# A change to a kernel

A Trainium2 kernel in Tile. Each change is traced through the code before it is run; then its result is given, and at the end why.

## The inputs

From the reference program:

~~~python
D_MODEL = 1024
BATCH = 1
SEQ = 2048
DEPTH = 1
CHUNK = 64
BAND_PREV = 8
BAND = (BAND_PREV + 1) * CHUNK
REL_CLIP = 256
N_REL = REL_CLIP + CHUNK
W_A = D_MODEL // 2
HEAD_A = 64
H_A = W_A // HEAD_A
W_B = D_MODEL // 2
HEAD_B = 64
H_B = W_B // HEAD_B
DECAY_LORA = 64
A_LORA = 64
GATE_LORA = 128
D_FF = 4 * D_MODEL
ATT_COLS = 3 * W_A
RWKV_COLS = 3 * W_B + DECAY_LORA + A_LORA + GATE_LORA
GATE_COLS = 2 * D_MODEL
IN_COLS = ATT_COLS + RWKV_COLS + GATE_COLS
RMS_EPS = 1e-6
GN_EPS = HEAD_B * 1e-5
NEG_INF = -1e30
kernel_name = "chunked_attn_rwkv7_gated_hybrid"
_drawn_inputs = setup_inputs
def setup_inputs(seed: int = 0) -> dict:
    key = jax.random.key(seed)
    ks = jax.random.split(key, 24)
    L = DEPTH
    def nrm(k, shape, scale):
        return jax.random.normal(k, shape, jnp.float32) * scale
    return {
        "x": nrm(ks[0], (BATCH, SEQ, D_MODEL), 1.0),
        "pre_mix_g": 1.0 + nrm(ks[1], (L, D_MODEL), 0.05),
        "w_in": nrm(ks[2], (L, D_MODEL, IN_COLS), D_MODEL ** -0.5),
        "gate_bias": nrm(ks[3], (L, GATE_COLS), 0.1),
        "rel_bias": nrm(ks[4], (L, H_A, N_REL), 0.5),
        "shift_mu": jax.random.uniform(ks[5], (L, RWKV_COLS), jnp.float32),
        "w0": jax.random.uniform(ks[6], (L, W_B), jnp.float32, -5.0, 0.5),
        "w2": nrm(ks[7], (L, DECAY_LORA, W_B), 0.1),
        "a0": nrm(ks[8], (L, W_B), 0.1),
        "a2": nrm(ks[9], (L, A_LORA, W_B), A_LORA ** -0.5),
        "g2": nrm(ks[10], (L, GATE_LORA, W_B), GATE_LORA ** -0.5),
        "k_k": 0.85 + nrm(ks[11], (L, W_B), 0.05),
        "k_a": 1.0 + nrm(ks[12], (L, W_B), 0.05),
        "r_k": nrm(ks[13], (L, H_B, HEAD_B), 0.1),
        "ln_x_w": 1.0 + nrm(ks[14], (L, W_B), 0.05),
        "ln_x_b": nrm(ks[15], (L, W_B), 0.05),
        "proj_a": nrm(ks[16], (L, W_A, D_MODEL), W_A ** -0.5),
        "proj_b": nrm(ks[17], (L, W_B, D_MODEL), W_B ** -0.5),
        "w_out": nrm(ks[18], (L, D_MODEL, D_MODEL), D_MODEL ** -0.5),
        "post_mix_g": 1.0 + nrm(ks[19], (L, D_MODEL), 0.05),
        "pre_ffn_g": 1.0 + nrm(ks[20], (L, D_MODEL), 0.05),
        "w_up": nrm(ks[21], (L, D_MODEL, D_FF), D_MODEL ** -0.5),
        "w_down": nrm(ks[22], (L, D_FF, D_MODEL), D_FF ** -0.5),
        "post_ffn_g": 1.0 + nrm(ks[23], (L, D_MODEL), 0.05),
    }
def setup_inputs(seed=0):
    import zlib
    import numpy as np
    out = dict(_drawn_inputs(seed))
    spreads = {}
    factors = {}
    for name, (base, spread) in spreads.items():
        noise = np.random.default_rng([zlib.crc32(name.encode()), seed]).standard_normal(out[name].shape)
        drawn = base * np.exp(spread * noise) if base else spread * noise
        out[name] = __import__('jax').numpy.asarray(drawn.astype(out[name].dtype))
    for name, factor in factors.items():
        out[name] = (out[name] * factor).astype(out[name].dtype)
    return out
~~~

## The kernel

This version passes the check below. Parts that the changes do not touch are left out, as marked.

~~~python
import math
from contextlib import ExitStack
from itertools import chain
import concourse.bass as bass
import concourse.tile as tile
from concourse import mybir
from concourse.masks import make_identity
F32 = mybir.dt.float32
BF16 = mybir.dt.bfloat16
F32R = mybir.dt.float32r
AF = mybir.ActivationFunctionType
ALU = mybir.AluOpType
AX = mybir.AxisListType
PSUM = bass.MemoryType.PSUM
DRAM = bass.MemoryType.DRAM
P = 128
D = 1024
KB = D // P
FF = 4096
HW = 512
NP = 4
G = 512
GT = G // P
C = 64
# ... lines 25 to 51 left out
    "bk30": 474,
    "bo3": 474,
    "x0": 440,
    "z0": 48, "a0": 48, "ss0": 110, "v0": 110, "bk00": 131, "bk01": 131, "bo0": 131, "at0": 131, "A00": 146, "A01": 146,
    "z1": 146, "a1": 146, "ss1": 227, "v1": 227, "w0": 227, "bk10": 240, "bk11": 240, "bo1": 246, "at1": 240,
    "A10": 258, "A11": 258, "z2": 290, "a2": 290, "w1": 290,
    "ss2": 350, "v2": 350, "bk20": 384, "bk21": 384, "bo2": 390, "at2": 545, "A20": 396, "A21": 396,
    "z3": 404, "a3": 404, "w2": 545, "t10": 440, "ss3": 456, "v3": 474, "t20": 456, "ug0": 470, "ug1": 470,
    "at3": 600, "w3": 600,
    "yt10": 600, "yt11": 600, "t11": 626, "t21": 639, "ug2": 652, "ug3": 652,
}
BANKS = {
    **{f"bk{p}{h}": "r" for p in range(2) for h in range(2)}, "A01": "r", "A11": "r",
# ... lines 65 to 70 stand in the diff
GATE0 = 1536 + 1792
def advance(steps, n=None):
    while n is None or n > 0:
        if next(steps, steps) is steps:
            return
        n = n and n - 1
class Block:
    def __init__(self, tc, a, out):
        self.tc, self.nc, self.a, self.out = tc, tc.nc, a, out
        self.S = a["x"].shape[0]
        self.NG = self.S // G
    def load_raw(self, src, k, n):
        raw = self.wp.tile([P, k, n], F32, tag="raw", name="wraw")
        self.nc.sync.dma_start(raw, src)
        return raw
    def wsplit(self, src, tag, k, n, bufs=2, lower=None):
# ... lines 87 to 89 left out
        hi = w.tile([P, k, n], F32R, tag=tag + "h", bufs=bufs, name="whi")
        lo = w.tile([P, k, n], F32R, tag=tag + "l", bufs=bufs, name="wlo")
        self.split(hi, lo, raw, lower)
        return hi, lo
    def split(self, hi, lo, src, lower=None):
        high = self.high = self.nc.scalar.copy(hi, src)
        lower = lower or self.nc.vector
        self.low = lower.tensor_tensor(lo, src, hi.bitcast(F32), ALU.subtract).ins
        return high.ins
    def mm3(self, ps, terms, by_part=False):
        nc = self.nc
        n, last, mm = 0, 3 * len(terms) - 1, []
        pairs = [((lh, rh), (lh, rl), (ll, rh)) for lh, ll, rh, rl in terms]
        for l, r in chain(*(zip(*pairs) if by_part else pairs)):
            mm.append(nc.tensor.matmul(ps, l, r, start=n == 0, stop=n == last).ins)
            n += 1
        return mm
    def queue_behind(self, ins, first):
        info = mybir.DependencyInfo(mybir.DependencyClass.NoSync, mybir.DependencyReason.DATA)
        self.tc.add_manual_dep(ins, first.name, info, reason="order of TensorE's queue")
    def place(self, mm, n):
        self.places.append((mm.ins, n))
# ... lines 112 to 114 left out
    def bank_of(self, name):
        pool, tag = {"a": (self.pa, "a"), "r": (self.pr, "wus"), "y": (self.py, "y")}[BANKS.get(name, "a")]
        return lambda shape, label: pool.tile(shape, F32, tag=tag, name=label)
    def placed(self):
        for ins, n in self.places:
            self.queue_behind(ins, self.dl[n])
    def w_in(self, col):
        return self.a["w_in"][col // P].rearrange("p (k n) -> p k n", k=KB)
    def follow(self):
        for ins, done in zip((self.high.ins, self.low), self.emptied[-3] if len(self.emptied) > 2 else ()):
            if done is not None:
                self.queue_behind(ins, done.ins)
    def dense(self, col):
        first = bool(self.raws)
        wh, wl = self.wsplit(self.w_in(col), "w", KB, P, lower=self.nc.gpsimd if first else None)
        if first:
            n = 1 - len(self.raws)
            self.queue_behind(self.high.ins, self.highs[n])
        self.follow()
        ps = self.pd.tile([P, G], F32, tag="d", name="psd")
        terms = [(wh[:, k], wl[:, k], self.h[0][:, k], self.h[1][:, k]) for k in range(KB)]
        if first:
            pairs = [(u, h) for u, _, h, _ in terms] + [(v, h) for _, v, h, _ in terms] + [(u, l) for u, _, _, l in terms]
            self.mm = [
                self.nc.tensor.matmul(ps, l, r, start=n == 0, stop=n == len(pairs) - 1).ins
                for n, (l, r) in enumerate(pairs)
            ]
            self.queue_behind(self.mm[0], self.last_idle)
            if self.idle is not None:
                for i in range(BETWEEN):
                    self.queue_behind(self.mm[i + 1], self.idle(1, self.mm[i]))
                self.idle = None
        else:
            self.mm = self.mm3(ps, terms, True)
        self.dl += self.mm
        return ps
    def rstd(self, pool, ssq, scale, eps, post=None):
        nc = self.nc
        v = pool.tile([P, 1], F32, tag="rs_v", bufs=4, name="rs_v")
        v_ins = nc.gpsimd.tensor_scalar(v, ssq, scale, eps, ALU.mult, ALU.add)
        r = pool.tile([P, 1], F32, tag="rs_r", bufs=4, name="rs_r")
        r_ins = nc.gpsimd.tensor_tensor(r, v, self.nhalf[:, 0:1], ALU.pow)
        self.roots = v_ins.ins, r_ins.ins
        if post is not None:
            r2 = pool.tile([P, 1], F32, tag="rs_p", bufs=4, name="rs_p")
            nc.gpsimd.tensor_scalar(r2, r, post, None, ALU.mult)
            r = r2
        return r
    def gain(self, pool, src, name, bufs=1):
        t = pool.tile([P, D], F32, tag="gain", bufs=bufs, name=name)
        self.gained = self.nc.sync.dma_start(t, src[None, :].to_broadcast((P, D))).ins
        return t
    def constants(self, ctx, mixing):
        tc, nc, a = self.tc, self.nc, self.a
        keep = ctx.enter_context(tc.tile_pool(name="const", bufs=1))
        cp = mixing.enter_context(tc.tile_pool(name="mconst", bufs=1, side="right"))
        dp = ctx.enter_context(tc.tile_pool(name="scratch", bufs=1, space=DRAM))
        nrow = sum(n for _, n in ROWS)
        self.cst = cp.tile([P, nrow], F32, name="cst")
        nc.sync.dma_start(self.cst, a["cst"])
        off, at = {}, 0
# ... lines 176 to 179 left out
        self.ident = keep.tile([P, P], F32, name="ident")
        make_identity(nc, self.ident)
# ... lines 182 to 195 left out
        for h in range(2):
            nc.vector.tensor_copy(self.id64[h * C : h * C + C], self.ident[h * C : h * C + C, h * C : h * C + C])
        self.cmat = cp.tile([P, P], F32, name="cmat")
        nc.vector.scalar_tensor_tensor(
            self.cmat, self.bones.bitcast(F32), -1.0 / C, self.ident, op0=ALU.mult, op1=ALU.add
        )
        self.masks = cp.tile([P, 2, C], F32, name="masks")
        for t, op in ((self.masks[:, 1], ALU.is_gt), (self.masks[:, 0], ALU.is_ge)):
            nc.vector.memset(t, 1.0)
            for h in range(2):
                sl = t[h * C : h * C + C]
                nc.gpsimd.affine_select(
                    sl, sl, [[1, C]], op, 0.0, base=0, channel_multiplier=-1
# ... lines 209 to 214 left out
        self.st = [cp.tile([P, C], F32, name=f"st{p}") for p in range(NP)]
        for t in self.st:
# ... lines 217 to 220 left out
        with tc.tile_pool(name="setup", bufs=1, side="right") as sp:
            eye = sp.tile([2, 32, 16], F32, name="eye")
            nc.vector.memset(eye, 1.0)
            nc.gpsimd.affine_select(
                eye, eye, [[1, 32], [-2, 16]], ALU.is_equal, 0.0, base=0, channel_multiplier=-1
# ... lines 226 to 228 left out
            for x in ("w2", "a2"):
                raw2.append(sp.tile([P, HW], F32, name="raw2"+x))
                for h in range(2):
                    nc.sync.dma_start(raw2[-1][h * C : h * C + C], a[x])
            behind = lambda x: self.queue_behind(x.ins, self.last_low)
            for par in range(2):
                r = slice(par * C, par * C + C)
                nc.scalar.copy(self.wh[par], raw2[par])
                o = slice(C - par * C, P - par * C)
                nc.vector.memset(self.wl[par][o].bitcast(F32), 0.0)
                behind(nc.vector.tensor_tensor(
                    self.wl[par][r], raw2[par][r], self.wh[par][r].bitcast(F32), ALU.subtract
# ... lines 241 to 249 left out
        def derived(name, src, n, s1, s2=None):
            t = cp.tile([P, n], F32, name=name)
            if s2 is None:
                nc.vector.tensor_scalar(t, src, s1, None, ALU.mult)
            else:
                nc.vector.tensor_scalar(t, src, s1, s2, ALU.mult, ALU.add)
# ... lines 256 to 286 left out
    def alloc_h(self):
        hi = self.hp.tile([P, KB, G], F32R, tag="hh", name="hh")
        lo = self.hp.tile([P, KB, G], F32R, tag="hl", name="hl")
        return hi, lo
    def first_norm(self, sp, pt):
# ... lines 292 to 294 left out
        for t in range(GT):
            xs.append(sp.tile([P, D], F32, tag="x", bufs=GT, name="x"))
# ... lines 297 to 303 left out
        last = None
        def turn(n, behind=None):
            nonlocal last
            for i in range(n):
# ... lines 308 to 314 left out
                last = mm
# ... lines 316 to 324 left out
        first = self.scaled
# ... lines 326 to 332 left out
    def next_norm(self, g, sp, pt):
        pin, dma = self.tc.keep_in_program_order, self.nc.sync.dma_start
        xs = []
        def load(t):
            xs.append(sp.tile([P, D], F32, tag="x", bufs=2, name="x"))
# ... lines 338 to 381 left out
    def lower(self, ks, behind=None):
        hi, lo = self.h
# ... lines 384 to 391 left out
        ps = self.dense(RW0 + blk * P)
# ... lines 393 to 396 left out
        self.emptied.append((nc.scalar.activation(out, ps, AF.Copy, scale=self.omu[:, blk : blk + 1]), None))
# ... lines 398 to 402 left out
    def lora_wa(self, g):
        nc, lp = self.nc, self.lp
        rows = [slice(0, C), slice(C, P)]
# ... lines 406 to 408 left out
        self.lo = []
        for par in range(2):
# ... lines 411 to 416 left out
        ps = self.bank_of("za"[par] + str(p))([P, G], ("ps_z", "ps_a")[par])
# ... lines 418 to 430 left out
        nc.scalar.activation(lg, lg, AF.Tanh, scale=0.5)
# ... lines 432 to 434 left out
    def rwkv_pre(self, g, p, rp, NA, out, between):
        nc = self.nc
        pc = slice(p * P, (p + 1) * P)
        col = slice(p, p + 1)
# ... lines 439 to 466 left out
        nc.scalar.activation(Ei, cum, AF.Exp, scale=-1.0)
# ... lines 468 to 473 left out
        nc.scalar.activation(sq, k, AF.Square, scale=self.kk[:, col])
        pss = self.bank_of(f"ss{p}")([P, GT, 2], "ps_ss")
# ... lines 476 to 485 left out
        for par in range(2):
# ... lines 487 to 496 left out
        nc.scalar.activation(tk, ta, AF.Identity, scale=self.hka[:, col], bias=self.c1[:, col])
# ... lines 498 to 502 left out
        for par in range(2):
            rw = slice(par * C, par * C + C)
# ... lines 505 to 541 left out
        for h in range(2):
            cs = slice(h * 4, h * 4 + 4)
            pst = self.bank_of(f"bk{p}{h}")([P, 4, 2, C], "ps_bk")
# ... lines 545 to 559 left out
        for h in range(2):
            bank = self.bank_of(f"A{p}{h}")
            both = [bank([P, 4, P], "ps_A") for _ in range(2)]
            for j in range(4):
                c = h * 4 + j
                for par, psA in enumerate(both):
                    rw = slice(par * C, par * C + C)
# ... lines 567 to 579 left out
        for par in range(2):
# ... lines 581 to 614 left out
        for par in range(2):
# ... lines 616 to 618 left out
        for par in range(2):
            nc.gpsimd.tensor_copy(XT[par * C : par * C + 32, :, :, 0:32], XD[par * C : par * C + 32])
        self.X1, self.XT, self.Z = X1, XT, XZ[:, 1]
    def rwkv_blocks(self, Rs, b):
        nc, X1, XT = self.nc, self.X1, self.XT
        first, second = [], []
        Z = self.Z
        parts = [(slice(r, r + 32), slice(r + 32, r + C)) for r in (0, C)]
        ps = self.pa.tile([P, 2, NC, 32], F32, tag="a", name="ps_t1")
# ... lines 628 to 633 left out
        for lo, hi in parts:
            nc.scalar.copy(Z[hi], ps[hi])
        ps = self.pa.tile([P, 2, NC, 32], F32, tag="a", name="ps_t2")
# ... lines 637 to 643 left out
        for lo, hi in parts:
# ... lines 645 to 647 left out
    def rwkv_turn(self, p, AR):
        nc = self.nc
        rows = [slice(0, C), slice(C, P)]
        WA = self.xp.tile([P, NC, 2, C], F32, tag="WA", name="WA")
        ps = self.bank_of(f"at{p}")([P, 4, P], "ps_at")
# ... lines 653 to 656 left out
        for par in range(2):
# ... lines 658 to 660 left out
    def rwkv_values(self, p, R):
        nc = self.nc
        SV, BR, WA = (R[x] for x in ("SV", "BR", "WA"))
        rows = [slice(0, C), slice(C, P)]
        ps = self.bank_of(f"w{p}")([P, NC, C], "ps_w")
        for c in range(NC):
            for par in range(2):
                ow = rows[1 - par]
# ... lines 669 to 672 left out
    def rwkv_trans(self, b, Rs):
        nc, xp = self.nc, self.xp
        rows = [slice(0, C), slice(C, P)]
        halves = [slice(0, 4), slice(4, 8)]
        banks = ((self.pa, "a"), (self.pr, "wus"))
        for q, R in enumerate(Rs):
            XT, WA, SV = (R[x] for x in ("XT", "WA", "SV"))
            GT = R["GT"] = xp.tile([P, NC, C], F32, tag="GT", name="GT")
# ... lines 681 to 693 left out
        for q, R in enumerate(Rs):
            AR, SV, GT, BR = (R[x] for x in ("AR", "SV", "GT", "BR"))
            pool, tag = banks[q]
            TQ = R["TQ"] = xp.tile([P, NC, 2, C], F32, tag="TQ", name="TQ")
            for h, cs in enumerate(halves):
                ps = pool.tile([P, 4, 2, C], F32, tag=tag, name="ps_tq")
                for j in range(4):
                    c = h * 4 + j
                    for par in range(2):
                        nc.tensor.matmul(
                            ps[rows[par], j], GT[rows[par], c], BR[rows[par], c, par, 0:2], start=True, stop=True
                        )
                nc.vector.tensor_tensor(
                    TQ[:, cs, 0], ps[:, :, 0], self.id64[:, None, :].to_broadcast((P, 4, C)), ALU.add
                )
                nc.vector.tensor_tensor(TQ[:, cs, 1], ps[:, :, 1], AR[:, 0, cs], ALU.add)
            Y = R["Y"] = self.py.tile([P, NC, C], F32, tag="y", name="ps_y")
            for c in range(NC):
                for par in range(2):
                    nc.tensor.matmul(Y[rows[par], c], BR[:, c, par, 1], SV[:, c, par], start=c == 0, stop=False)
            S0 = R["S0"] = xp.tile([P, NC, C], F32, tag="GT", name="S0")
            ps = self.pa.tile([P, NC, C], F32, tag="a", name="ps_s0")
            for c in range(NC):
                for par in range(2):
                    nc.tensor.matmul(ps[rows[par], c], BR[:, c, par, 0], SV[:, c, par], start=True, stop=True)
            nc.vector.tensor_tensor(S0, ps, R["gC"][:, :, None].to_broadcast((P, NC, C)), ALU.mult)
            R["ST"] = xp.tile([P, NC - 1, C], F32, tag="ST", name="ST")
            yield
    def rwkv_chunk(self, p, c, R):
        nc = self.nc
        TQ, ST, Y = (R[x] for x in ("TQ", "ST", "Y"))
        S = self.st[p] if c == 0 else ST[:, c - 1]
        ps = self.pr.tile([P, C], F32, tag="wus", name="ps_st")
        rows = [slice(0, C), slice(C, P)]
        for r in rows:
            mm = nc.tensor.matmul(ps[r], TQ[r, c, 0], S[r], start=True, stop=True)
            if r.start == 0:
                self.pin(mm, f"st{p}{c}")
        for r in rows:
            nc.tensor.matmul(Y[r, c], TQ[r, c, 1], S[r], start=False, stop=c == NC - 1)
        nc.vector.scalar_tensor_tensor(
            ST[:, c] if c < NC - 1 else self.st[p], ps, R["gC"][:, c : c + 1], R["S0"][:, c],
            op0=ALU.mult, op1=ALU.add,
        )
    def rwkv_post(self, p, R):
        nc = self.nc
        pc = slice(p * P, (p + 1) * P)
        col = slice(p, p + 1)
# ... lines 742 to 745 left out
        nc.vector.tensor_reduce(var, yq, AX.X, ALU.add)
        nc.gpsimd.tensor_scalar(var, var, 1.0 / C, GN_EPS, ALU.mult, ALU.add)
# ... lines 748 to 750 left out
        nc.vector.tensor_tensor(yn, Y, rs[:, :, None].to_broadcast((P, NC, C)), ALU.mult)
# ... lines 752 to 756 left out
        for h in range(2):
            ps = self.pr.tile([C, 4, P], F32, tag="wus", name="ps_yt")
            for j in range(4):
                mm = nc.tensor.transpose(ps[:, j], yn[:, h * 4 + j], self.ident)
                if j == 0:
                    self.pin(mm, f"yt{p}{h}")
            cs = slice(h * 4, h * 4 + 4)
            nc.scalar.activation(
                yf3[0:C, cs], ps[:, :, 0:C], AF.Identity, scale=self.gw[0:C, col], bias=self.gb[0:C, col]
            )
            nc.scalar.activation(
                yf3[C:P, cs], ps[:, :, C:P], AF.Identity, scale=self.gwo[:, col], bias=self.gbo[:, col]
            )
        self.tc.keep_in_program_order(nc.vector.tensor_tensor(yf, yf, bv, ALU.add))
        ps = self.py.tile([P, G], F32, tag="y", name="ps_g")
        mm = self.mm3(ps, [(*(x[:, pc] for x in self.g2), *self.lg)])
        if f"g{p}" in PINS:
            self.places.append((mm[0], PINS[f"g{p}"]))
        nc.vector.tensor_tensor(yf, yf, ps, ALU.mult)
        nc.gpsimd.dma_start(self.yd[p], yf)
    def gate(self, i):
        nc = self.nc
        ps = self.dense(GATE0 + i * P)
        t = self.sp.tile([P, G], F32, tag="gate", bufs=2, name="gate")
        self.emptied.append((nc.scalar.activation(t, ps, AF.Tanh, scale=0.5, bias=self.hgb[:, i : i + 1]), None))
        nc.scalar.dma_start(self.gd[i], t)
    def phase_rwkv(self, g, quads):
        tc = self.tc
        with ExitStack() as ctx:
            def pool(name, bufs, **kw):
                return ctx.enter_context(tc.tile_pool(name=name, bufs=bufs, reuse_waits="tile", **kw))
            rp = pool("rw", 3)
# ... lines 789 to 793 left out
            self.pa = pool("rwpa", 2, space=PSUM)
            self.pr = pool("rwpr", 2, space=PSUM)
            self.py = pool("rwpy", 2, space=PSUM)
# ... lines 797 to 855 left out
            def load(b):
                sums.append(next(quads)(b))
# ... lines 858 to 872 left out
            load([self.tmp("cmb") for _ in range(4)])
            ops = chain(*sums)
            for i in range(19):
                advance(rec, 1)
                if i == 1:
                    load([self.tmp("cmb") for _ in range(4)])
# ... lines 879 to 886 left out
            advance(sums[-1], 2)
            gate()
            advance(sums[-1], 2)
            post = [self.rwkv_post(2 + q, nxt[q]) for q in range(2)]
            for p in post:
                advance(p, 1)
            gate(LAST)
            for p in post:
                advance(p)
            gate(2 * KB)
            self.placed()
    def recurrence(self, b, Rs):
        for c in range(NC):
            for q in range(2):
                self.rwkv_chunk(2 * b + q, c, Rs[q])
            yield
    def att_pair(self, g, p, beside):
        nc, ap = self.nc, self.ap
        rows = [slice(0, C), slice(C, P)]
        first, lastg = g == 0, g == self.NG - 1
        KK = ap.tile([P, 2, 2, G], F32R, tag="KK", name="KK")
        VV = ap.tile([P, 2, GT, 2, 2, C], F32R, tag="VV", name="VV")
        if not first:
# ... lines 910 to 931 stand in the diff
        copied = nc.scalar.copy(vf, ps)
        self.emptied.append((copied, None))
        self.copied = copied.ins
        pst = self.pt.tile([P, GT, P], F32, tag="t", name="ps_vt")
        for t in range(GT):
            nc.tensor.transpose(pst[:, t], vf[:, t * P : (t + 1) * P], self.ident)
        pv4 = pst.rearrange("p t (e d) -> p t e d", d=C)
        for t in range(GT):
            nc.scalar.copy(VV[:, 1, t, :, 0], pv4[:, t])
            nc.vector.tensor_tensor(VV[:, 1, t, :, 1], pv4[:, t], VV[:, 1, t, :, 0].bitcast(F32), ALU.subtract)
        if not lastg:
            nc.gpsimd.dma_start(self.kc[p], KK[:, :, 1].bitcast(F32))
            nc.gpsimd.dma_start(self.vc[p], VV[:, 1].bitcast(F32))
        self.finish(p - 1)
        advance(beside, 1)
# ... lines 947 to 1008 stand in the diff
            return
        nc, ap = self.nc, self.ap
        ya, sm = self.unscaled.pop(p)
# ... lines 1012 to 1018 stand in the diff
        nc.vector.tensor_tensor(ya, ya, ps, ALU.mult)
        self.split(self.ya[0][:, p], self.ya[1][:, p], ya)
        self.low_of_last = self.low
    def build_bias(self, sp, dp, behind):
        nc = self.nc
        self.skew = dp.tile([8, P * 769], F32, name="skew")
        band = self.band = dp.tile([8, 768], F32, name="band")
        ext = sp.tile([8, 768], F32, name="ext")
        nc.sync.dma_start(ext[:, 383:703], self.a["rel_rev"])
        nc.gpsimd.memset(ext[:, 703:768], 0.0)
        behind(nc.vector.tensor_scalar(ext[:, 383:703], ext[:, 383:703], -1.0, None, ALU.mult))
        nc.vector.tensor_copy(ext[:, 0:383], ext[:, 383:384].to_broadcast((8, 383)))
# ... lines 1031 to 1045 left out
    def load_bias(self, h):
        nc = self.nc
        t = self.ap.tile([P, 640], F32, tag="bias", name="bias")
        rows = self.skew[h][0 : P * 768].rearrange("(q m) -> q m", m=768)
        nc.sync.dma_start(t, rows[:, 127 : 127 + 640])
        return t
    def bias_corners(self):
        far = self.tmp("far", (P, C))
        self.nc.gpsimd.memset(far, -NEG)
        rows = self.skew[:, 0 : P * 768].rearrange("h (q m) -> q h m", m=768)
        for q, c in ((slice(0, C), 127 + 576), (slice(C, P), 127)):
            self.nc.sync.dma_start(rows[q, :, c : c + C], far[q, None, :].to_broadcast((C, 8, C)))
    def phase_attention(self, g):
        tc, nc = self.tc, self.nc
        self.yctx = ExitStack()
        yp = self.yctx.enter_context(tc.tile_pool(name="ya", bufs=1, side="right", reuse_waits="tile"))
        self.ya = self.alloc_y(yp)
        yp.tile([P, 120], F32, tag="pad", bufs=1, name="pad")
        self.bp = self.yctx.enter_context(tc.tile_pool(name="br", bufs=2, side="right", reuse_waits="tile"))
        with ExitStack() as ctx:
            e = ctx.enter_context
            self.ap = e(tc.tile_pool(name="at", bufs=2, reuse_waits="tile"))
# ... lines 1068 to 1086 stand in the diff
            self.ap.tile([P, 80], F32, tag="pad", bufs=1, name="pad")
            y = self.load_y()
            self.finish(NP - 1)
            for i in range(KB):
                nc.gpsimd.dma_start(self.md[i], self.branch(y, 1, i))
    def alloc_y(self, yp):
        return [yp.tile([P, NP, G], F32R, tag="y" + x, bufs=1, name="y" + x) for x in "hl"]
    def load_y(self):
        nc, ap = self.nc, self.ap
        hi, lo = [ap.tile([P, NP, G], F32R, tag=t, name="y" + x) for t, x in (("KK", "h"), ("VV", "l"))]
        for p in range(NP):
            y = ap.tile([P, G], F32, tag=("y", "vf")[p % 2], bufs=1, name="yraw")
            nc.sync.dma_start(y, self.yd[p])
            self.split(hi[:, p], lo[:, p], y)
        return hi, lo
    def branch(self, y, br, i):
# ... lines 1103 to 1110 left out
        ps = self.pd.tile([P, G], F32, tag="d", name="ps_p")
        self.mm3(ps, [(wh[:, k], wl[:, k], y[0][:, k], y[1][:, k]) for k in range(NP)])
        self.emptied.append((None, nc.vector.scalar_tensor_tensor(t, t, 1.0, ps, op0=ALU.add, op1=ALU.mult)))
        return t
    def phase_merge(self, g, o, op, between, beside):
        tc, nc, a = self.tc, self.nc, self.a
        with ExitStack() as ctx:
            e = ctx.enter_context
            cp = e(tc.tile_pool(name="mgc", bufs=1, reuse_waits="tile"))
            po = e(tc.tile_pool(name="mgpo", bufs=4, space=PSUM, reuse_waits="tile"))
# ... lines 1121 to 1123 left out
            for i in range(KB):
                mb = self.bp.tile([P, G], F32, tag="mb", bufs=3, name="mb")
                nc.sync.dma_start(mb, self.md[i])
                t = self.branch(self.ya, 0, i)
                nc.vector.tensor_tensor(t, t, mb, ALU.add)
                self.merged = self.split(mh[:, i], ml[:, i], t)
            self.yctx.close()
            for n in range(2):
                ps = [po.tile([P, 512], F32, tag="o", name="ps_o") for _ in range(GT)]
                for k in range(KB):
# ... lines 1134 to 1136 left out
                    for t in range(GT):
                        ts = slice(t * P, (t + 1) * P)
                        for j, (l, r) in enumerate(((mh, wh), (mh, wl), (ml, wh))):
# ... lines 1140 to 1146 left out
                ns = slice(n * 512, (n + 1) * 512)
                for t in range(GT):
                    sq = op.tile([P, 512], F32, tag="sqo", bufs=2, name="sqo")
                    squares = nc.scalar.activation(sq, ps[t], AF.Square, accum_out=self.ssq[:, g, t, n : n + 1])
                    scaled = nc.vector.tensor_tensor(o[t][:, ns], ps[t], gp[:, ns], ALU.mult)
                if n == 0:
                    self.banks = squares.ins, scaled.ins
            advance(between)
    def residual(self, g, mp, bank):
        nc = self.nc
        for t in range(GT):
            ts = slice(t * P, (t + 1) * P)
# ... lines 1159 to 1163 left out
            nc.gpsimd.tensor_tensor(s[:, 0:1], s[:, 0:1], s[:, 1:2], ALU.add)
            r = self.rstd(mp, s[:, 0:1], 0.25 / D, RMS_EPS, post=0.5)
            nc.vector.scalar_tensor_tensor(x, o, r, x, op0=ALU.mult, op1=ALU.add)
            nc.gpsimd.dma_start(self.x1[g][ts], x)
            ssq = mp.tile([P, 1], F32, tag="ssqo", bufs=4, name="ssq2")
            nc.scalar.activation(o, x, AF.Square, accum_out=ssq)
            r = self.rstd(mp, ssq, 1.0 / D, RMS_EPS)
            self.queue_behind(nc.scalar.activation(o, x, AF.Copy, scale=r).ins, self.copied)
            yield
            for h in range(2):
                ps = bank()
                for j in range(4):
                    k = h * 4 + j
                    nc.tensor.transpose(ps[:, j], o[:, k * P : (k + 1) * P], self.ident)
                f = mp.tile([P, 4, P], F32, tag="hf", bufs=2, name="hf")
                g2 = self.g2c[:, h * 4 : h * 4 + 4, None].to_broadcast((P, 4, P))
                nc.vector.tensor_tensor(f, ps, g2, ALU.mult)
                nc.gpsimd.dma_start(self.ht[g][:, h * 4 : h * 4 + 4, ts], f)
            yield
    def combine(self, b, load, store):
# ... lines 1184 to 1187 left out
        for n, (o, x, y) in enumerate(((0, 1, 0), (1, 3, 1), (3, 3, 0), (2, 2, 3))):
            self.tc.keep_in_program_order(nc.vector.tensor_tensor(b[o], b[x], b[y], ALU.subtract))
# ... lines 1190 to 1194 left out
    def combinations(self, half):
        dma = self.nc.gpsimd.dma_start
        KH = KB // 2
        g0, g1 = (self.ht[2 * half + i] for i in range(2))
        for k in range(KH):
            src = (g0[:, k], g1[:, k], g0[:, KH + k], g1[:, KH + k])
            yield lambda b, get=dma, src=src, k=k: self.combine(
                b, lambda i, t: get(t, src[i]), lambda i, t: dma(self.td[half][:, i, k], t)
            )
    def down_combinations(self):
        dma = self.nc.gpsimd.dma_start
        rows = self.a["w_down"].rearrange("(i j p) (h n) -> i j h p n", j=2, p=P, h=2)
        for i in range(FF // P // 2):
            yield lambda b, get=dma, i=i: self.combine(
                b, lambda c, t: get(t, rows[i, c // 2, c % 2]), lambda c, t: dma(self.wd[c][i // 2][:, i % 2], t)
            )
    def load_in_order(self, dst, src):
        self.tc.keep_in_program_order(self.nc.sync.dma_start(dst, src))
# ... lines 1213 to 1215 left out
    def split_here(self, hi, lo):
        high = self.nc.scalar.copy(hi, lo.bitcast(F32))
        self.nc.vector.tensor_tensor(lo, lo.bitcast(F32), hi.bitcast(F32), ALU.subtract)
        return high.ins
    def first_half(self, g, bp):
        bh, bl = self.b1 = [bp.tile([P, KB, G], F32R, tag="b" + x, name="b" + x) for x in "hl"]
        for k in range(0, KB, 2):
            ks = slice(k, k + 2)
            self.nc.sync.dma_start(bl[:, ks].bitcast(F32), self.ht[g][:, ks])
            high = self.split_here(bh[:, ks], bl[:, ks])
            self.queue_behind(high, self.second if g else self.merged)
            yield
    def phase_up(self, half, zp, rp, cb, pn, early):
        tc, nc, a = self.tc, self.nc, self.a
        KH = KB // 2
        lo4, hi4 = slice(0, KH), slice(KH, KB)
        with ExitStack() as ctx:
            e = ctx.enter_context
            tb = e(tc.tile_pool(name="ht", bufs=1, reuse_waits="tile"))
            up = e(tc.tile_pool(name="up", bufs=1, reuse_waits="tile"))
            late = e(tc.tile_pool(name="ops2", bufs=1, side="right", reuse_waits="tile"))
            sp = e(tc.tile_pool(name="ops", bufs=1, side="right", reuse_waits="tile"))
# ... lines 1238 to 1242 left out
            T = {
                n: [tb.tile([P, KH, G], F32R, name=n + x) for x in "hl"] for n in ("t4", "b22", "t1", "t3", "t2")
            }
            def operands():
                td, g1 = self.td[half], self.ht[2 * half + 1]
                for n, src in (
                    ("t2", td[:, 3]), ("t3", td[:, 1]), ("t1", td[:, 0]), ("b22", g1[:, hi4]), ("t4", td[:, 2])
                ):
                    h, l = T[n]
                    for k in (0, 2):
                        ks = slice(k, k + 2)
                        nc.sync.dma_start(l[:, ks].bitcast(F32), src[:, ks])
                        self.queue_behind(self.split_here(h[:, ks], l[:, ks]), copied)
# ... lines 1256 to 1264 left out
            def parts(src, tag, n):
                pool = sp if tag in ("a1", "s12") else late
                hl = [pool.tile([P, n, P], F32R, tag=tag + x, name=tag + x) for x in "hl"]
                self.cast = self.split(*hl, src)
                return [[x[:, i : i + KH] for x in hl] for i in range(0, n, KH)]
            def hidden(dst, src, x):
                nc.vector.tensor_tensor(dst, src, x, ALU.add)
                self.relu = nc.scalar.activation(dst, dst, AF.Relu).ins
                nc.scalar.activation(dst, dst, AF.Square)
            def keep(q, i, src):
                nc.gpsimd.dma_start(self.xd[q][i // 2][:, i % 2], src)
            def first(i, src):
# ... lines 1277 to 1280 left out
            def sums(i, x):
                for o, l, r, op in ((3, X[:, 2], X[:, 1], ALU.add), (4, X[:, 3], x, ALU.subtract),
                                    (5, x, X[:, 2], ALU.subtract), (6, X[:, 0], X[:, 4], ALU.subtract)):
# ... lines 1284 to 1286 left out
            for i in range(early):
                A11, A12 = parts(load(2 * i), ("a1", "s12", "s3", "a1", "s3", "s12", "s3", "a1")[i], KB)
# ... lines 1289 to 1296 left out
            last = None
            for i in range(FF // P // 2):
# ... lines 1299 to 1337 left out
                last = i, x
            sums(*last)
    def phase_down(self, half, zp, rp, cb, pn, beside_of):
# ... lines 1341 to 1343 left out
        with ExitStack() as ctx:
            e = ctx.enter_context
            cp = e(tc.tile_pool(name="ffu", bufs=1, reuse_waits="tile"))
            op = e(tc.tile_pool(name="ffo", bufs=2, side="right", reuse_waits="tile"))
            bp = e(tc.tile_pool(name="ffb", bufs=2, side="right", reuse_waits="tile"))
            ring = e(tc.tile_pool(name="ring", bufs=2, side="right", reuse_waits="tile"))
            pt = e(tc.tile_pool(name="ffp", bufs=2, space=PSUM, reuse_waits="tile"))
# ... lines 1351 to 1355 left out
            c0, c1 = slice(0, G), slice(G, D)
# ... lines 1357 to 1406 left out
            def final(t):
# ... lines 1408 to 1412 left out
                rows = slice(g * G + ts.start, g * G + ts.stop)
# ... lines 1414 to 1424 left out
                for n in (1, 0):
                    ns = slice(n * G, (n + 1) * G)
                    scaled = nc.vector.scalar_tensor_tensor(
# ... lines 1428 to 1470 left out
    def run(self):
        tc, e = self.tc, None
        with ExitStack() as ctx, ExitStack() as mixing:
# ... lines 1474 to 1479 left out
            self.hp = e(tc.tile_pool(name="h", bufs=1))
            with tc.tile_pool(name="p0", bufs=2, reuse_waits="tile") as sp, \
                 tc.tile_pool(name="p0p", bufs=4, space=PSUM, reuse_waits="tile") as pt:
# ... lines 1483 to 1485 left out
            for g in range(self.NG):
                self.phase_rwkv(g, sums)
                self.phase_attention(g)
                with ExitStack() as c:
                    cmb = c.enter_context(tc.tile_pool(name="p1", bufs=1, reuse_waits="tile"))
                    if g + 1 == self.NG:
                        cmb.tile([P, 4 * G], F32, tag="pad", name="pad")
                    sp = c.enter_context(tc.tile_pool(name="p0", bufs=2, reuse_waits="tile"))
                    if g + 1 < self.NG:
                        sp.tile([P, 32], F32, tag="pad", bufs=1, name="pad")
                    pt = c.enter_context(tc.tile_pool(name="p0p", bufs=2, space=PSUM, reuse_waits="tile"))
                    op = c.enter_context(tc.tile_pool(name="mo", bufs=1, reuse_waits="tile"))
                    if g + 1 == self.NG:
                        cmb = c.enter_context(tc.tile_pool(name="p2", bufs=1, reuse_waits="tile"))
# ... lines 1500 to 1507 left out
            zp = e(tc.tile_pool(name="z", bufs=2, reuse_waits="tile"))
            bp = e(tc.tile_pool(name="b", bufs=1, reuse_waits="tile"))
            rp = e(tc.tile_pool(name="raw", bufs=4, side="right", reuse_waits="tile"))
            cb = e(tc.tile_pool(name="cb", bufs=3, side="right", reuse_waits="tile"))
            pn = e(tc.tile_pool(name="ffpd", bufs=4, space=PSUM, reuse_waits="tile"))
# ... lines 1513 to 1533 left out
ROWS = [
# ... lines 1535 to 1537 left out
def layout(inputs):
# ... lines 1539 to 1548 left out
    rows = [np.asarray(inputs[name])[0].reshape(n, P) for name, n in ROWS]
# ... lines 1550 to 1566 left out
~~~

## The check

Each version is built for the chip and then run in the instruction-level simulator with its race detector on. The run must end, and the outputs must be finite and agree with the reference within bounds. A version can fail by a data race, a semaphore race, a deadlock, NaN or inf, wrong values, a read of memory that it has not written, or a refusal by the build. The simulator fills memory that was never written with NaN and refuses most reads of bytes that still belong to an earlier tile. Tile gives a tile its slot at its first write; tiles of one tag take their slots in the order in which the code first writes them, while other ready work may be reordered; a deadlock over slots is found when the kernel is built.

## Change 1, to the kernel above

~~~diff
--- before.py
+++ after.py
@@ -65,6 +65,11 @@
     "at0": "y", "z1": "y", "a1": "y", "w0": "y", "at1": "y", "w1": "y",
     "bk20": "r", "bk21": "r", "at2": "a", "w2": "a", "A21": "r", "at3": "a", "w3": "a", "bo1": "y", "bo2": "y", "z3": "y", "a3": "y",
 }
+ORDERS = (
+    ("0a", "1a") * 3,
+    ("0a", "1b", "1b", "0a", "1b", "0a", "1a", "0b", "1a", "0b", "1a", "0b"),
+)
+SCB, PTB = 4, 4
 DEC = math.exp(-0.5)
 ATT0 = 0
 RW0 = 1536
@@ -910,22 +915,15 @@
             nc.sync.dma_start(KK[:, :, 0].bitcast(F32), self.kc[p])
             nc.sync.dma_start(VV[:, 0].bitcast(F32), self.vc[p])
         ps = self.dense(ATT0 + p * P)
-        QA = ap.tile([P, 2, G], F32R, tag="QA", name="QA")
-        QB = ap.tile([P, 2, G], F32R, tag="QB", name="QB")
-        for par in range(2):
-            rw, ow = rows[par], rows[1 - par]
-            nc.scalar.activation(QA[rw, par], ps[rw], AF.Copy, scale=-0.125)
-            act = nc.scalar.activation(QB[ow, par], ps[rw], AF.Copy, scale=-0.125)
-            for dst in (QB[rw, par], QA[ow, par]):
-                dve = nc.vector.scalar_tensor_tensor(
-                    dst, ps[rw], -0.125, QA[rw, par].bitcast(F32), op0=ALU.mult, op1=ALU.subtract
-                )
+        QQ = ap.tile([P, 2, G], F32R, tag="QQ", name="QQ")
+        act = nc.scalar.activation(QQ[:, 0], ps, AF.Copy, scale=-0.125)
+        dve = nc.vector.scalar_tensor_tensor(
+            QQ[:, 1], ps, -0.125, QQ[:, 0].bitcast(F32), op0=ALU.mult, op1=ALU.subtract
+        )
         self.emptied.append((act, dve))
         ps = self.dense(ATT0 + HW + p * P)
-        for par in range(2):
-            rw, ow = rows[par], rows[1 - par]
-            act = nc.scalar.copy(KK[rw, par, 1], ps[rw])
-            dve = nc.vector.tensor_tensor(KK[ow, par, 1], ps[rw], KK[rw, par, 1].bitcast(F32), ALU.subtract)
+        act = nc.scalar.copy(KK[:, 0, 1], ps)
+        dve = nc.vector.tensor_tensor(KK[:, 1, 1], ps, KK[:, 0, 1].bitcast(F32), ALU.subtract)
         self.emptied.append((act, dve))
         ps = self.dense(ATT0 + 2 * HW + p * P)
         vf = ap.tile([P, G], F32, tag="vf", bufs=1, name="vf")
@@ -947,62 +945,66 @@
         ya = ap.tile([P, G], F32, tag="ya", name="ya")
         sm = ap.tile([P, 2 * GT], F32, tag="sm", name="sm")
         self.unscaled[p] = ya, sm
-        for par in range(2):
-            pv = self.pv.tile([P, 2, 2 * P], F32, tag="pv", name="ps_pv")
-            bias = self.load_bias(2 * p + par)
-            Kv = KK[:, par].rearrange("p h n -> p (h n)")
-            for half in range(2):
-                PTh, PTl = self.pts[self.npt % 2]
-                self.npt += 1
-                for b in range(2):
-                    qb = half * 2 + b
-                    k0 = qb * P if not first else G
-                    n = (qb + 5) * P - k0
-                    s0 = 640 - n
-                    h1 = (n // 2) if n > 512 else n
-                    pss = self.psc.tile([P, 1024], F32, tag="s", name="ps_s")
-                    c0 = 512 - h1 if n > 512 else 0
-                    qs = slice(qb * P, (qb + 1) * P)
-                    for lo_, w in ((0, h1), (h1, n - h1)):
-                        if not w:
-                            continue
-                        for i, q in enumerate((QA, QB)):
-                            nc.tensor.matmul(
-                                pss[:, c0 + lo_ : c0 + lo_ + w], q[:, par, qs],
-                                Kv[:, k0 + lo_ : k0 + lo_ + w], start=i == 0, stop=i == 1,
-                            )
-                    sc = ap.tile([P, 640], F32, tag="sc", name="sc")
-                    mn = ap.tile([P, 1], F32, tag="mn", bufs=4, name="mn")
-                    least = nc.vector.tensor_tensor_reduce(
-                        sc[:, 0:n], bias[:, s0:640], pss[:, c0 : c0 + n], 1.0, 3.0e38,
-                        ALU.add, ALU.min, mn,
+        bias = [self.load_bias(2 * p + h) for h in range(2)]
+        Kv = [KK[:, x].rearrange("p h n -> p (h n)") for x in range(2)]
+        for qb in range(GT):
+            k0 = qb * P if not first else G
+            n = (qb + 5) * P - k0
+            s0, nk = 640 - n, n // P
+            qs = slice(qb * P, (qb + 1) * P)
+            pss = self.psc.tile([P, 1536], F32, tag="s", name="ps_s")
+            base = (0, 1024) if n <= 512 else (128, 768)
+            cuts = {"a": (slice(0, n),) * 2} if n <= 512 else {
+                "a": (slice(0, 384), slice(n - 384, n)), "b": (slice(384, n), slice(0, n - 384)),
+            }
+            done = {}
+            for x in ORDERS[n > 512]:
+                h, cut = int(x[0]), x[1]
+                i = done[x] = done.get(x, -1) + 1
+                w = cuts[cut][h]
+                nc.tensor.matmul(
+                    pss[:, base[h] + w.start : base[h] + w.stop], QQ[rows[h], i == 1, qs],
+                    Kv[i == 2][rows[h], k0 + w.start : k0 + w.stop], start=i == 0, stop=i == 2,
+                )
+            if qb % 2 == 0:
+                pv = self.pv.tile([P, 2, 2 * P], F32, tag="pv", name="ps_pv")
+            parts = []
+            for h in range(2):
+                sc = ap.tile([P, 640], F32, tag="sc", bufs=SCB, name="sc")
+                mn = ap.tile([P, 1], F32, tag="mn", bufs=4, name="mn")
+                least = nc.vector.tensor_tensor_reduce(
+                    sc[:, 0:n], bias[h][:, s0:640], pss[:, base[h] : base[h] + n], 1.0, 3.0e38,
+                    ALU.add, ALU.min, mn,
+                )
+                if p and qb + h == 0:
+                    self.queue_behind(self.low_of_last, least.ins)
+                col = h * GT + qb
+                nc.scalar.activation(
+                    sc[:, 0:n], sc[:, 0:n], AF.Exp, scale=-1.0, bias=mn, accum_out=sm[:, col : col + 1]
+                )
+                pst = self.pt.tile([P, 5, P], F32, tag="t", name="ps_pt")
+                for j in range(nk):
+                    nc.tensor.transpose(pst[:, j], sc[:, j * P : (j + 1) * P], self.ident)
+                hi, lo = (ap.tile([P, 5, P], F32R, tag="P" + x, bufs=PTB, name="PT" + x) for x in "hl")
+                nc.scalar.copy(hi[:, 0:nk], pst[:, 0:nk])
+                nc.vector.tensor_tensor(lo[:, 0:nk], pst[:, 0:nk], hi[:, 0:nk].bitcast(F32), ALU.subtract)
+                parts.append((hi, lo))
+            for h in range(2):
+                terms = [(x, j) for x in parts[h] for j in range(nk)]
+                for i, (x, j) in enumerate(terms):
+                    kb = k0 // P + j
+                    st = VV[:, kb // GT, kb % GT, h].rearrange("p s d -> p (s d)")
+                    nc.tensor.matmul(
+                        pv[:, h, qb % 2 * P : (qb % 2 + 1) * P], st, x[:, j], start=i == 0, stop=i == len(terms) - 1
                     )
-                    if p and par + qb == 0:
-                        self.queue_behind(self.low_of_last, least.ins)
-                    col = par * GT + qb
-                    nc.scalar.activation(
-                        sc[:, 0:n], sc[:, 0:n], AF.Exp, scale=-1.0, bias=mn, accum_out=sm[:, col : col + 1]
+            if qb % 2:
+                y2 = ap.tile([C, 2, 2 * P], F32, tag="y2", bufs=1, name="y2")
+                nc.scalar.copy(y2, pv[C:P])
+                for h in range(2):
+                    nc.vector.tensor_tensor(
+                        ya[rows[h], (qb - 1) * P : (qb + 1) * P], pv[0:C, h], y2[:, h], ALU.add
                     )
-                    nk = n // P
-                    pst = self.pt.tile([P, 5, P], F32, tag="t", name="ps_pt")
-                    for j in range(nk):
-                        nc.tensor.transpose(pst[:, j], sc[:, j * P : (j + 1) * P], self.ident)
-                    kt0 = b + 5 - nk
-                    hv = PTh[:, kt0 : kt0 + nk, b * P : (b + 1) * P]
-                    lv = PTl[:, kt0 : kt0 + nk, b * P : (b + 1) * P]
-                    nc.scalar.copy(hv, pst[:, 0:nk])
-                    nc.vector.tensor_tensor(lv, pst[:, 0:nk], hv.bitcast(F32), ALU.subtract)
-                kts = [kt for kt in (5, 0, 1, 2, 3, 4) if not first or half * 2 + kt >= GT]
-                terms = [(x, kt) for x in (PTh, PTl) for kt in kts]
-                for i, (x, kt) in enumerate(terms):
-                    kb = half * 2 + kt
-                    st = VV[:, kb // GT, kb % GT, par].rearrange("p s d -> p (s d)")
-                    nc.tensor.matmul(pv[:, half], st, x[:, kt], start=i == 0, stop=i == len(terms) - 1)
-            pvf = pv.rearrange("p h q -> p (h q)")
-            y2 = ap.tile([C, G], F32, tag="y2", bufs=1, name="y2")
-            nc.scalar.copy(y2, pvf[C:P])
-            nc.vector.tensor_tensor(ya[rows[par]], pvf[0:C], y2, ALU.add)
-            if par == 0:
+            if qb == 1:
                 advance(beside, 1)
     def finish(self, p):
         if p < 0:
@@ -1012,7 +1014,7 @@
         nc.vector.reciprocal(sm, sm)
         each = ap.tile([P, GT, 2, C], F32, tag="each", bufs=1, name="each")
         nc.scalar.copy(each, sm.rearrange("p (e q) -> p q e", q=GT)[:, :, :, None].to_broadcast((P, GT, 2, C)))
-        ps = self.pv.tile([P, GT, P], F32, tag="pv", name="ps_rb")
+        ps = self.pt.tile([P, GT, P], F32, tag="t", name="ps_rb")
         for qb in range(GT):
             nc.tensor.transpose(ps[:, qb], each[:, qb].rearrange("p e d -> p (e d)"), self.ident)
         ps = ps.rearrange("p q n -> p (q n)")
@@ -1068,19 +1070,12 @@
             pp = e(tc.tile_pool(name="atp", bufs=1, reuse_waits="tile"))
             self.psc = e(tc.tile_pool(name="atps", bufs=1, space=PSUM, reuse_waits="tile"))
             self.pt = e(tc.tile_pool(name="atpt", bufs=1, space=PSUM, reuse_waits="tile"))
-            self.pv = e(tc.tile_pool(name="atpv", bufs=2, space=PSUM, reuse_waits="tile"))
-            self.pts, self.npt = [], 0
-            for i in range(2):
-                t = [pp.tile([P, 6, 2 * P], F32R, name=f"PT{x}{i}") for x in "hl"]
-                for y in t:
-                    nc.gpsimd.memset(y[:, 0, P : 2 * P].bitcast(F32), 0.0)
-                    nc.gpsimd.memset(y[:, 5, 0:P].bitcast(F32), 0.0)
-                self.pts.append(t)
+            self.pv = e(tc.tile_pool(name="atpv", bufs=1, space=PSUM, reuse_waits="tile"))
             self.unscaled = {}
             beside = iter(())
             if g:
                 beside = self.residual(
-                    g - 1, pp, lambda: self.pv.tile([P, 4, P], F32, tag="pv", name="ps_ht")
+                    g - 1, pp, lambda: self.pt.tile([P, 4, P], F32, tag="t", name="ps_ht")
                 )
             for p in range(NP):
                 self.att_pair(g, p, beside)
~~~

### Trace

1. The diff, hunk by hunk.
- Hunk 1: adds `ORDERS` (issue order of the score matmuls) and `SCB, PTB = 4, 4`.
- Hunk 2: `QA`/`QB` become one `QQ` [P, 2, G], index 0 high, 1 low. `KK[:, 0, 1]` becomes high, `KK[:, 1, 1]` low, both heads on their own rows.
- Hunk 3: the loop runs over `qb` with both heads inside. `pss` grows to [P, 1536]; scores become three K=64 matmuls per head on row tiles 0 and 64; `sc` gets 4 slots; new tags `Ph`, `Pl`; `pv` is allocated per pair of `qb`; `y2` becomes [C, 2, 256].
- Hunk 4: `ps_rb` moves from `self.pv` to `self.pt`, tag "t".
- Hunk 5: `atpv` drops to 1 buffer, `self.pts` and its memsets go, `ps_ht` moves to tag "t".

2. PSUM banks. Before: `pss` 4096 B = 2 banks, tag "t" 5·128·4 = 2560 B = 2, `pv` 1 bank × 2 = 2; sum 6. After: `pss` 6144 B = 3, "t" 2, `pv` 1; sum 6. `ps_rb` and `ps_ht` are 2048 B and fit the "t" slot. The total is unchanged.

3. SBUF per partition. Removed: `QA`, `QB` 2 × 4096 × 2 = 16384 B; `pts` 4 × 6144 = 24576 B. Added: `QQ` 8192 B; `sc` two more slots, 5120 B; `Ph`, `Pl` 2 × 4 × 2560 = 20480 B. `y2` stays 2048 B. Net 33792 − 40960 = −7168 B.

4. Q and K. The low part is `ps·(−0.125) − QQ[:, 0]` on all 128 partitions, one PSUM input and one SBUF input. `KK[:, x, 1]` is written whole. `self.kc[p]` stores `KK[:, :, 1]` and reloads into `KK[:, :, 0]`, so the previous group arrives in the new layout. Index `i == 1` picks the low Q, `i == 2` the low K: i=0 high·high, i=1 Qlow·Khigh, i=2 Qhigh·Klow. The indices are Python booleans; the indexing code is not printed, and the same holds for the list `Kv[i == 2]`, which Python accepts.

5. Score columns, g = 0. `k0 = 512`; qb=0 gives n=128, qb=3 gives n=512, so `base = (0, 1024)` and `ORDERS[0]`. Head 0 writes [0, n) in bank 0, head 1 [1024, 1024+n) in bank 2. Each key occurs three times, `start` at i=0, `stop` at i=2. `Kv` columns 512..512+n lie in the current half, which step 4 writes. The two row tiles never share a bank here.

6. Score columns, g ≥ 1. `k0 = qb·128`, n=640, `base = (128, 768)`.
- "0a": w=[0,384), columns [128,512), bank 0.
- "0b": w=[384,640), columns [512,768), bank 1.
- "1a": w=[256,640), columns [1024,1408), bank 2.
- "1b": w=[0,256), columns [768,1024), bank 1.
Head 0 covers [128,768), head 1 [768,1408), each 640 columns, each matmul inside one bank. Counting `ORDERS[1]`: 0a at positions 0, 3, 5; 1b at 1, 2, 4; 1a at 6, 8, 10; 0b at 7, 9, 11. Three each. Last trip: qb=3, k0=384, reads up to 1024, the end of `Kv`.

7. Do the written-bits of bank 1 survive? 1b starts at position 1 and ends at 4. 0b starts at 7 with `start=True`, clearing the bank's bits but not its data; 1b is complete by then and only read afterwards. 0b accumulates at 9 and 11 with no other start in bank 1. The Trainium skill, page "PSUM — Partial Sum Buffer", states that matmuls start and complete in program order, so the sums are right if the issue order is the traced one.

8. Who orders the two writers of bank 1? "1b" takes `QQ[rows[1], ...]` and `Kv[..][rows[1], ...]`, starting at partition 64: row tile 64. "0b" takes `rows[0]`: row tile 0. Both outputs are `pss[:, ...]`, 128 partitions, so all four quadrants of bank 1 are written by both. The same PSUM page quotes the vendor that different row tiles cannot access one bank at the same time and that software must synchronise them, and it reports a collision error for two TensorE writes from different row tiles into one bank × quadrant. Both writes go to one tile, `pss`, on disjoint columns, and Tile gives two TensorE instructions queue order only. The printed loop carries no `queue_behind`, no wait and no read by another engine between position 4 and position 7.

9. Does the order in `ORDERS[1]` close it? Between the last 1b (position 4) and the first 0b (position 7) stand 0a (row tile 0) and 1a (row tile 64). An argument exists: 1a follows 1b on the same row tile, and 0b starts after 1a starts. The Trainium skill, page "TensorE: Matmul & The Clock Gate", says matmuls of different row groups run concurrently with starts a few nanoseconds apart and are monotone in start and end; it does not state that a matmul starts only once the previous one on its row tile has drained into PSUM. Start of 7 after start of 6 does not give end of 4 before start of 7 from any stated rule. No semaphore links them. The passing RWKV code puts row tiles in one bank only on different output partitions, or in separate tiles (`both = [bank(...) for _ in range(2)]`). The suspicion stands: first met at g=1, p=0, qb=0.

10. `pv`. qb=0: head 0 group on [0,128) runs start to stop, then head 1 on [256,384); qb=1 fills [128,256) and [384,512). Groups are sequential, full 128-row operands. `kb = k0//P + j`: g=0 gives 4..4+nk−1, all `VV[:, 1]`; g≥1, qb=3 gives 3..7. Only `x[:, j]` with j < nk is read, written by the copy and subtract, so the removed memsets leave no hole. At qb=1 and 3 all four regions are written before `y2` copies `pv[C:P]`; `ya[rows[h], ...]` gets all 512 columns, and `sm` columns h·4+qb cover 0..7.

11. Slots. `bias` needs two live tiles, pool `at` has `bufs=2`. `Ph`/`Pl` hold two live of four. Tag "t" has one slot: `ps_vt`, `ps_rb`, `ps_ht`, `ps_pt` are each read right after their transposes, and `residual` yields only with its `ps` consumed. `pv` with one slot is released by the `ya` adds at qb=1 before qb=2 writes. The edge from `low_of_last` to `least` at qb=h=0 was checked for a cycle: the split needs `least`, and `ps_pt` needs the slot `ps_rb` frees at `tensor_tensor(ya, ya, ps)`, which precedes the split and does not wait on `least`. No cycle.

12. Weighing. Space, coverage, arithmetic and slots close. The open point is bank 1 of `pss`, written from row tiles 64 and 0 with queue order alone, in every trip with g ≥ 1. The order was built to keep the two apart by two matmuls, and a detector that credits same-row-tile succession would let it pass. The printed lines give no synchronisation, so the forecast is a PSUM bank conflict, with a pass as the main alternative.

Verdict before the run: it fails with a data race (chance of passing: 42 in 100).

### Result

The version failed with a data race.

~~~text
PsumBankConflict: PSUM bank conflict (core 0): PE WRITE(ps_s_8147) and the earlier PE WRITE(ps_s_8147) both use PSUM bank 3, partitions 0-31, and nothing orders them: the earlier instruction is PE instruction #4184 and engine PE is only synchronized with PE instructions through #4179. PSUM collision: two Tensor Engine matmuls from different row tiles (stationary operands at SBUF partitions 64 and 0, tiling mode 64x128) write the same PSUM bank quadrant (partitions 0-127 and 0-127) without ordering. The PE array runs different row tiles of one tiling mode concurrently; on trn2 this is NRT error 1004 (PSUM_COLLISION) at 4 or more fp32 columns per matmul and silently wrong sums at 1-2 columns.
Prior Instruction I-8152 :  PE Matmult out=[dt.float32@ps_s_8147_set+768:[[1536, 128], [1, 256]]] in=[dt.float32r@KK_8002_set+132096:[[2048, 64], [1, 256]], dt.float32r@QQ_8037_set+65536:[[1024, 64], [1, 128]]] start_tensor_calc=False stop_tensor_calc=True tile_size=(64, 128) tile_position=(64, 0) 
Current Instruction I-8155 :  PE Matmult out=[dt.float32@ps_s_8147_set+512:[[1536, 128], [1, 256]]] in=[dt.float32r@KK_8002_set+384:[[2048, 64], [1, 256]], dt.float32r@QQ_8037_set:[[1024, 64], [1, 128]]] start_tensor_calc=True stop_tensor_calc=False tile_size=(64, 128) tile_position=(0, 0) 
~~~

## Trying a fix

Step 8 found it, step 9 kept it open: I-8152 is the last "1b" (row tile 64, `ps_s` +768), I-8155 the first "0b" (row tile 0, +512). A repair must supply a cross-engine wait; `least` of head 0 offers one within three banks.

~~~diff
--- before.py
+++ after.py
@@ -68,5 +68,5 @@
 ORDERS = (
     ("0a", "1a") * 3,
-    ("0a", "1b", "1b", "0a", "1b", "0a", "1a", "0b", "1a", "0b", "1a", "0b"),
+    ("0a", "1a") * 3 + ("0b",) * 3 + ("1b",) * 3,
 )
 SCB, PTB = 4, 4
@@ -959,12 +959,14 @@
             }
             done = {}
-            for x in ORDERS[n > 512]:
-                h, cut = int(x[0]), x[1]
-                i = done[x] = done.get(x, -1) + 1
-                w = cuts[cut][h]
-                nc.tensor.matmul(
-                    pss[:, base[h] + w.start : base[h] + w.stop], QQ[rows[h], i == 1, qs],
-                    Kv[i == 2][rows[h], k0 + w.start : k0 + w.stop], start=i == 0, stop=i == 2,
-                )
+            def scores(order):
+                for x in order:
+                    h, cut = int(x[0]), x[1]
+                    i = done[x] = done.get(x, -1) + 1
+                    w = cuts[cut][h]
+                    nc.tensor.matmul(
+                        pss[:, base[h] + w.start : base[h] + w.stop], QQ[rows[h], i == 1, qs],
+                        Kv[i == 2][rows[h], k0 + w.start : k0 + w.stop], start=i == 0, stop=i == 2,
+                    )
+            scores(ORDERS[n > 512][:9])
             if qb % 2 == 0:
                 pv = self.pv.tile([P, 2, 2 * P], F32, tag="pv", name="ps_pv")
@@ -977,4 +979,6 @@
                     ALU.add, ALU.min, mn,
                 )
+                if h == 0:
+                    scores(ORDERS[n > 512][9:])
                 if p and qb + h == 0:
                     self.queue_behind(self.low_of_last, least.ins)
~~~

Head 0's `least` waits for all "0b" writes and reads bank 1 of `pss`. Tile serializes two engines in one bank, so "1b" waits for `least`, and its `start` clears bits only after that read. The next `pss` waits for head 1's `least`. Three banks and all column ranges stay. The early matmuls number nine, and for g = 0 the second slice is empty. The risks are an untested later fault at g ≥ 1 and bank tracking on disjoint columns; a pass is likely. Chance of passing: 84 in 100.

The patched version passed the check.

The pass confirms that the patched order satisfies the checker; the patched version was not run on a chip. The patch cures the fault: `least` of head 0 puts a cross-engine wait between the two row tiles' writes into the shared bank. It gives up the alternation of "0b" with "1a", and for g ≥ 1 head 1's "1b" matmuls can no longer run beside any of head 0's score matmuls. The try's sentence "A repair must supply a cross-engine wait" is too strict, because keeping the two row tiles out of one bank also removes the fault. A separate PSUM tile per head would do that, and it needs a new bank budget: each head's 640 columns take two banks, so the scores would take four banks in place of three.

## Why change 1 failed

The rule comes from the message and from the Trainium skill, page "PSUM — Partial Sum Buffer": writes from different row tiles of one tiling mode into one bank × quadrant need software synchronisation, and queue order is not enough. That page reports error 1004 for such a collision at 4 or more fp32 columns, and these writes are 256 wide, so the hazard holds on a chip; whether the two intervening matmuls hide it there was not tested. Before the change each score matmul used all 128 rows.

The trace in hindsight. Step 8 decided it, on the column map of step 6. The result settles the doubt of steps 9 and 12: the checker gives no credit for the two matmuls between. Step 4 left the boolean index `i == 1` on unprinted indexing code; the patched version keeps it and passes. Step 9's RWKV comparison rested partly on left-out lines. Step 9's "first met at g=1, p=0, qb=0" fits the offset +384 into `KK` (k0 = 0 plus 384); g and p are likely, not named.

To carry over. When matmuls of one tiling mode take operand slices of fewer than 128 rows that start at different row tiles, map each output's columns to 2 KiB banks and check that no bank × quadrant is written from two row tiles without a wait or an explicit drain between. Spacing them apart in TensorE's queue is no synchronisation; another engine's read of the first tile's output, on which the second tile's write waits, supplies it, and a PSUM tile per row tile removes the shared bank.
